# A change to a kernel

A Trainium2 kernel in raw Bass. Each change is traced through the code before it is run; then its result is given, and at the end why.

## The inputs

From the reference program:

~~~python
D_MODEL = 1024
BATCH = 1
SEQ = 1024
DEPTH = 2
DEC_BATCH = 8
DEC_SEQ = 1
PAST_LEN = 8192
PAGE_SIZE = 128
N_MIXERS = 2
N_DN_LAYERS = (DEPTH + 1) // 2
N_S5_LAYERS = DEPTH // 2
DN_QK_HEADS = 8
DN_V_HEADS = 16
DN_HEAD_K = 128
DN_HEAD_V = 128
DN_KEY_DIM = DN_QK_HEADS * DN_HEAD_K
DN_VAL_DIM = DN_V_HEADS * DN_HEAD_V
DN_CONV_DIM = 2 * DN_KEY_DIM + DN_VAL_DIM
DN_CONV_W = 4
DN_CHUNK = 64
DN_IN_DIM = DN_CONV_DIM + DN_VAL_DIM + 2 * DN_V_HEADS
S5_GROUP = 16
S5_GROUPS = D_MODEL // S5_GROUP
S5_STATE = 64
FFN_HIDDEN = -(-(8 * D_MODEL) // (3 * 256)) * 256
EPS = 1e-6
kernel_name = 'hybrid_gdn_s5_decoder_step'
~~~

The reference program's inputs, by name, type and shape:

~~~text
x_prompt: float32 [1, 1024, 1024]
x_sample: float32 [8, 1, 1024]
state_dn_ssm: float32 [1, 8, 16, 128, 128]
state_dn_conv: float32 [1, 8, 3, 4096]
state_s5_re: float32 [1, 8, 64, 64]
state_s5_im: float32 [1, 8, 64, 64]
norm_mix_g: float32 [2, 1024]
norm_ffn_g: float32 [2, 1024]
final_norm_g: float32 [1024]
w_dn_in: float32 [1, 1024, 6176]
dn_conv_w: float32 [1, 4, 4096]
dn_a_log: float32 [1, 16]
dn_dt_bias: float32 [1, 16]
dn_norm_g: float32 [1, 128]
w_dn_out: float32 [1, 2048, 1024]
s5_a_re: float32 [1, 64, 64]
s5_a_im: float32 [1, 64, 64]
s5_log_dt: float32 [1, 64]
s5_b_re: float32 [1, 64, 64, 16]
s5_b_im: float32 [1, 64, 64, 16]
s5_c_re: float32 [1, 64, 16, 64]
s5_c_im: float32 [1, 64, 16, 64]
s5_d: float32 [1, 1024]
w_s5_glu: float32 [1, 1024, 2048]
w_ffn_in: float32 [2, 1024, 5632]
w_ffn_out: float32 [2, 2816, 1024]
~~~

## The kernel

This version passes the check below. Parts that the changes do not touch are left out, as marked.

~~~python
import math
from contextlib import ExitStack
import itertools
import numpy as np
import concourse.bass as bass
from concourse import mybir
F32 = mybir.dt.float32
F32R = mybir.dt.float32r
ALU = mybir.AluOpType
AF = mybir.ActivationFunctionType
P = 128
D = 1024
KT = D // P
T = 1024
B = 8
N = T + B
NC3 = 3
NB = N // NC3
# ... lines 19 to 22 left out
UW = KT * P
# ... lines 24 to 28 left out
NBLK = T // STEP
G16 = 16
NPAIR = 32
PQ = 4
SR = NPAIR // PQ
XC = NBLK + 1 + B
UC = XC + B
# ... lines 36 to 38 left out
def build(nc, dr, plan):
    ctx = ExitStack()
    with ctx:
# ... lines 42 to 47 left out
        hhi = sb("hhi", [P, KT, N], F32R, hc)
        hlo = sb("hlo", [P, KT, N], F32R, hc)
# ... lines 50 to 53 left out
        whi = sb("whi", [P, 2, UW], F32R)
        wlo = sb("wlo", [P, 2, UW], F32R)
# ... lines 56 to 58 left out
        ps = ctx.enter_context(nc.psum_tensor("ps", [P, 8, 512], F32))
# ... lines 60 to 90 left out
        sems = {"PE": sem("pe_steps"), "ACT": sem("act_steps"), "DVE": sem("dve_steps"), "POOL": sem("pool_steps")}
        class Eng:
# ... lines 93 to 97 left out
            def go(self, ins, *names):
                ins.then_inc(sems[self.who], 1)
                self.n += 1
                for name in names:
                    if name is not None:
                        plan[(self.who, self.pfx + name)] = self.n
                return ins
# ... lines 105 to 108 left out
            def after(self, who, name):
                value = plan.get((who, self.pfx + name))
                if value is None:
                    plan["missing"].add((who, self.pfx + name))
                    value = 1
                self.until(who, value)
# ... lines 115 to 121 left out
            def mark(self):
                self.do(nc.scalar.activation(eps_t[:, 1:2], eps_t[:, 0:1], AF.Copy), "marked")
            def end(self):
                plan[(self.who, self.pfx + "end")] = self.n
            def bank(self, name):
                b = plan.get(("bank", self.pfx + name))
                if b is None:
                    plan["missing"].add(("bank", self.pfx + name))
                    b = 0
                return b
            def meet(self):
                for who in sems:
                    value = plan.get((who, self.pfx + "end"), 0)
# ... lines 135 to 138 left out
        for ph, per, cnt in (("prolog", 1, 1), ("mix", UNITS_MIX, HQK), ("ffn0", UNITS_FFN, FT // 2),
                             ("glu", UNITS_GLU, KT), ("ffn1", UNITS_FFN, FT // 2)):
# ... lines 141 to 159 left out
        stream += list(range(unit_base["glu"][0], unit_base["ffn1"][0])) + ffn_units("ffn1")
        place = {u: k for k, u in enumerate(stream)}
        glu0 = place[unit_base["glu"][0]]
        assert sorted(stream) == list(range(N_UNITS))
        def blk(n):
            return slice(n * NB, (n + 1) * NB)
        def unit(ph, i, u):
            base, per = unit_base[ph]
            return base + i * per + u
        def wait_weights(p, u):
            p.e.wait_ge(w_split, place[u] + 1)
            return place[u] % 2
        def project(p, u, bank, name, ready=None):
            s = wait_weights(p, u)
            for n in range(NC3):
                if ready is not None:
                    ready(n)
                out = ps[:, bank(n), 0:NB]
                k = 0
                for kt in range(KT):
                    w_h = whi[:, s, kt * P:(kt + 1) * P]
                    w_l = wlo[:, s, kt * P:(kt + 1) * P]
                    for w, r in ((w_h, hhi), (w_h, hlo), (w_l, hhi)):
                        ins = nc.tensor.matmul(out, w, r[:, kt, blk(n)], start=k == 0, stop=k == 3 * KT - 1)
                        k += 1
                p.go(ins, f"{name}{n}")
            plan[("PE", f"unit{u}")] = p.n
        def project_pair(p, units, banks, names, ready):
            at = [wait_weights(p, u) for u in units]
            for n in range(NC3):
                ready(n)
                for u, s, bank, name in zip(units, at, banks, names):
                    out = ps[:, bank(n), 0:NB]
                    k = 0
                    for kt in range(KT):
                        w_h = whi[:, s, kt * P:(kt + 1) * P]
                        w_l = wlo[:, s, kt * P:(kt + 1) * P]
                        for w, r in ((w_h, hhi), (w_h, hlo), (w_l, hhi)):
                            ins = nc.tensor.matmul(out, w, r[:, kt, blk(n)], start=k == 0, stop=k == 3 * KT - 1)
                            k += 1
                    p.go(ins, f"{name}{n}")
                    plan[("PE", f"unit{u}")] = p.n
        def project_out(p, u, half, rhi, rlo, bank):
            s = wait_weights(p, u)
            for mm in range(4):
                m = 4 * half + mm
                for n in range(NC3):
                    out = ps[:, bank(m, n), 0:NB]
                    k = 0
                    for kt in range(2):
                        c = kt * 512 + mm * P
                        for w, r in ((whi, rhi), (whi, rlo), (wlo, rhi)):
                            ins = nc.tensor.matmul(out, w[:, s, c:c + P], r[:, kt, blk(n)], start=k == 0, stop=k == 5)
                            k += 1
                    p.go(ins, f"out{m}.{n}")
            plan[("PE", f"unit{u}")] = p.n
        def add_out(v):
            for m in range(KT):
                for n in range(NC3):
                    v.after("PE", f"out{m}.{n}")
                    v.do(nc.vector.tensor_tensor(x[:, m, blk(n)], ps[:, 3 * (m % 2) + n, 0:NB], x[:, m, blk(n)], ALU.add), f"x{m}.{n}")
        LOGEXP = "natural_log_exp_and_others"
        RING = 6
        def ring(buf, k):
            return buf[:, :, :].rearrange("p a n -> p (a n)")[:, k % RING * NB:(k % RING + 1) * NB]
        def square_by(n, kt, last=False):
# ... lines 226 to 228 left out
        def sums(p, n, bank, last=False):
            w = "f" if last else ""
            b = bank("ACT", w + f"ln{n}")
            for kt in range(KT):
                p.after(square_by(n, kt, last), w + f"sq{n}.{kt}")
                p.go(nc.tensor.matmul(ps[:, b, 0:NB], ones[:, :], ring(nsq, KT * n + kt), start=kt == 0, stop=kt == KT - 1), w + f"ss{n}.{kt}")
        def square(e, n, kt, ready=None, last=False):
# ... lines 236 to 241 left out
            if e.who == "ACT":
                e.go(nc.scalar.activation(ring(nsq, k), x[:, kt, blk(n)], AF.Square), w + f"sq{n}.{kt}")
            else:
                e.go(nc.vector.tensor_tensor(ring(nsq, k), x[:, kt, blk(n)], x[:, kt, blk(n)], ALU.mult), w + f"sq{n}.{kt}")
        def root(a, n, last=False):
            w = "f" if last else ""
            a.after("PE", w + f"ss{n}.{KT - 1}")
            a.do(nc.scalar.activation(nr[:, blk(n)], ps[:, a.bank(w + f"ln{n}"), 0:NB], AF.Ln, bias=eps_t[:, 0:1], scale=1.0 / D), w + f"ln{n}")
            a.do(nc.scalar.activation(nr[:, blk(n)], nr[:, blk(n)], AF.Exp, scale=-0.5), w + f"rms{n}")
        def norm_blocks_act(a, ready=None):
            nc.scalar.preload_act_table_set(LOGEXP)
            mine = [(n, kt) for n in range(NC3) for kt in range(KT) if square_by(n, kt) == "ACT"]
            ahead = [s for s in mine if KT * s[0] + s[1] < KT + RING]
            rest = mine[len(ahead):]
            for n, kt in ahead:
                square(a, n, kt, ready)
            for n in range(NC3):
                root(a, n)
                for kt in range(KT):
                    a.after("DVE", f"h{n}.{kt}")
                    a.go(nc.scalar.activation(hhi[:, kt, blk(n)], ring(nh, KT * n + kt), AF.Copy), f"hi{n}.{kt}")
                    if rest and (n == 0 or kt < 2):
                        square(a, *rest.pop(0), ready)
        def norm_blocks_dve(v, gi, ready=None):
# ... lines 266 to 271 left out
            for k in range(NC3 * KT + 2):
                n, kt = divmod(k, KT)
                if n < NC3:
                    if k >= RING:
                        v.after("DVE", f"lo{(k - RING) // KT}.{(k - RING) % KT}")
                    v.after("ACT", f"rms{n}")
                    v.go(V.scalar_tensor_tensor(ring(nh, k), x[:, kt, blk(n)], gains[:, gi, kt:kt + 1], nr[:, blk(n)], ALU.mult, ALU.mult), f"h{n}.{kt}")
                if k >= 2:
                    n, kt = divmod(k - 2, KT)
                    v.after("ACT", f"hi{n}.{kt}")
                    v.go(V.tensor_tensor(hlo[:, kt, blk(n)], ring(nh, k - 2), hhi[:, kt, blk(n)].bitcast(F32), ALU.subtract), f"lo{n}.{kt}")
        def normed(p, n):
            p.after("DVE", f"lo{n}.{KT - 1}")
# ... lines 285 to 337 left out
        def pro_pe(p):
            p.e.wait_ge(const_ready, 1)
            def low_bank(who, name):
                plan[("bank", p.pfx + name)] = int(name[-1])
# ... lines 342 to 344 left out
            project(p, unit("prolog", 0, 0), lambda n: 3 + n, "ba", lambda n: normed(p, n))
# ... lines 346 to 352 left out
            p.go(nc.tensor.matmul(ps[:, 1, 0:128], bst[:, 6, 256:384], upin[:, :], start=True, stop=True), "row")
# ... lines 354 to 357 left out
        def pro_act(a):
            a.e.wait_ge(const_ready, 1)
            norm_blocks_act(a, lambda n, kt: a.e.wait_ge(in_x[n], 16) if kt == 0 or (n, kt) == (1, 4) else None)
            for n in range(NC3):
                a.after("PE", f"ba{n}")
                a.do(nc.scalar.activation(ba[:, blk(n)], ps[:, 3 + n, 0:NB], AF.Copy), "ba")
# ... lines 364 to 371 left out
            a.go(nc.scalar.activation(bst[:, 6, 0:128], ps[:, 1, 0:128], AF.Copy))
# ... lines 373 to 380 left out
        def pro_dve(v):
# ... lines 382 to 403 left out
            flat = lambda a_: a_.rearrange("p c h -> p (c h)")
# ... lines 405 to 474 left out
        def zone(a_):
            return slice(Z * a_, Z * a_ + Z)
        def of_p(r=slice(0, P)):
            return ps[r, LP, 0:4 * Z].rearrange("p (j n) -> p j n", n=Z)
        def of_ty(r=slice(0, P)):
# ... lines 480 to 484 left out
        def f4(a_):
            return a_.rearrange("p a b -> p (a b)")
        def gate_cols(q):
            return slice(QCH * CH * q, QCH * CH * (q + 1)) if q < NQ else slice(T, N)
        def gate_buf(w):
            return gsq[:, :, 0:w] if w > B else gsq[:, :, QCH * CH:]
        def chunk(q, c):
            return slice((QCH * q + c) * CH, (QCH * q + c + 1) * CH)
# ... lines 493 to 499 left out
        def mix_pe(p):
# ... lines 501 to 503 left out
            def use(b, who, name):
# ... lines 505 to 507 left out
                plan[("bank", p.pfx + name)] = b
                return b
            def take(who, name):
                nonlocal dense
                dense += 1
                b = DENSE[(dense - 1) % 7]
                if b in free:
                    free[b] = base + dense / 100
                return use(b, who, name)
# ... lines 517 to 520 left out
            def dense_steps(i, t):
                u = unit("mix", i, t)
                s = wait_weights(p, u)
                for n in range(NC3):
                    b = take("ACT", f"{i}.cv{t}.{n}" if t < 4 else f"{i}.z{t - 4}.{n}")
                    k = 0
                    for kt in range(KT):
                        w_h = whi[:, s, kt * P:(kt + 1) * P]
                        w_l = wlo[:, s, kt * P:(kt + 1) * P]
                        for w, r in ((w_h, hhi), (w_h, hlo), (w_l, hhi)):
                            ins = nc.tensor.matmul(ps[:, b, 0:NB], w, r[:, kt, blk(n)], start=k == 0, stop=k == 3 * KT - 1)
# ... lines 532 to 535 left out
                    if n == NC3 - 1:
                        plan[("PE", f"unit{u}")] = p.n
                    yield
            def gate(g, w, bank=take):
# ... lines 540 to 542 left out
            def norm(i, j):
                p.after("DVE", f"{i}.sq{j}")
                for n in range(NC3):
                    b = take("ACT", f"{i}.ln{j}.{n}")
                    p.go(nc.tensor.matmul(ps[:, b, 0:NB], ones[:, :], sqr[j][:, blk(n)], start=True, stop=True), f"{i}.nk{j}.{n}")
# ... lines 548 to 598 left out
            def out_piece(e, m, n, bank):
                u = unit("mix", e, 6 + m // 4)
# ... lines 601 to 604 left out
                for kt in range(2):
                    c = kt * 512 + (m % 4) * P
                    for w, r in ((whi, ohi), (whi, olo), (wlo, ohi)):
                        ins = nc.tensor.matmul(ps[:, b, 0:NB], w[:, s, c:c + P], r[:, kt, blk(n)], start=k == 0, stop=k == 5)
                        k += 1
                p.go(ins, f"{e}.out{m}.{n}")
                if n == NC3 - 1:
                    plan[("PE", f"unit{u}")] = p.n
# ... lines 613 to 705 left out
            for i in range(HQK):
                e = i - 1
                dense, base = (0 if i else 2), i * NQ * SLOTS - 1
                for k, _ in enumerate(dense_steps(i, 0)):
# ... lines 710 to 713 left out
                for k, _ in enumerate(dense_steps(i, 1)):
# ... lines 715 to 726 left out
                gram(i, 0, take)
# ... lines 728 to 738 left out
            for k in range(8):
                chain(e, NQ - 1, k)
                out_piece(e, k, 0, take)
            gate(f"{e}.{NQ - 1}.", QCH * CH)
            for n in (1, 2):
                for m in range(KT):
                    out_piece(e, m, n, take)
        def mix_act(a):
            A = nc.scalar
            def evac(i, t):
# ... lines 749 to 753 left out
                for n in range(NC3):
                    a.after("PE", g + f"c{t}.{n}")
                    src = ps[:, a.bank(g + f"cv{t}.{n}"), 0:NB]
                    a.go(A.activation(pre[:, t % 2, 3 + n * NB:3 + (n + 1) * NB], src, AF.Copy), g + f"pre{t}")
                    a.go(A.activation(qkv[:, t, blk(n)], src, AF.Copy, scale=cw[:, i, t, 3:4]), g + f"cv{t}.{n}", g + f"cv{t}")
# ... lines 759 to 761 left out
            def root(i, j):
                g = f"{i}."
                for n in range(NC3):
                    a.after("PE", g + f"nk{j}.{n}")
                    a.go(A.activation(sqr[j][:, blk(n)], ps[:, a.bank(g + f"ln{j}.{n}"), 0:NB], AF.Ln, bias=eps_t[:, 0:1]), g + f"ln{j}.{n}")
# ... lines 767 to 772 left out
            def gate_hi(g, cols, free):
# ... lines 774 to 776 left out
                a.go(A.activation(ohi[:, :, cols], qkv[:, 2:4, cols], AF.Copy), g + "ohi")
# ... lines 778 to 781 left out
            def spread_t(i, q):
                g = f"{i}.{q}."
                a.after("DVE", g + "TY4")
                for z in range(2):
                    a.go(A.activation(TOP[zone(z), :, zone(z)], TY[q % 2][zone(z), :, 0:Z], AF.Copy), g + "TOP")
            def spread_y(i, q, zones):
                for z in zones:
                    a.go(A.activation(YY[q % 2][zone(z), :, zone(z)], TY[q % 2][zone(z), :, Z:2 * Z], AF.Copy), f"{i}.{q}.YD")
            def fifth(i, q):
                g = f"{i}.{q}."
                a.after("PE", g + "PY5")
                a.go(A.activation(TOP[zone(1), :, 0:Z], of_ty(zone(1))[:, :, 0:Z], AF.Copy), g + "T5")
                for z in (2, 0):
                    a.go(A.activation(YY[q % 2][zone(z), :, zone(z + 1)], of_ty(zone(z))[:, :, Z:2 * Z], AF.Copy), g + "Y5")
            def chain(i, q, k):
# ... lines 797 to 799 left out
                if k % 4 == 1:
# ... lines 801 to 803 left out
                    for h in range(2):
                        a.go(A.activation(vnew[:, h], ps[:, CB, 256 + h * P:256 + (h + 1) * P], AF.Copy, scale=tg[:, 0, h, cc:cc + 1]), g + f"vn{c}")
                elif k % 4 == 2:
                    a.after("PE", g + f"o{c}")
                    a.go(A.activation(qkv[:, 2:4, chunk(q, c)], ps[:, CB, 0:256].rearrange("p (h n) -> p h n", h=2), AF.Copy), g + f"o{c}")
            def slot(i, q, s):
# ... lines 810 to 825 left out
                if s == 8 and h is not None:
# ... lines 827 to 830 left out
                    a.go(A.activation(drt, ps[0:B, a.bank(f"{i}.drow{h}"), 0:P], AF.Copy), f"{i}.drow{h}")
# ... lines 832 to 836 left out
                if s == 11:
                    a.after("PE", g + "vT")
                    a.go(A.activation(f4(VB), ps[:, a.bank(g + "vb"), :], AF.Copy), g + "vb")
# ... lines 840 to 853 left out
            for i in range(HQK):
# ... lines 855 to 886 left out
                for t in range(2):
                    for n in range(NC3):
                        a.after("PE", g + f"c{4 + t}.{n}")
                        a.go(A.activation(zb[:, t, blk(n)], ps[:, a.bank(g + f"z{t}.{n}"), 0:NB], AF.Silu), g + f"z{t}.{n}")
                A.preload_act_table_set(LOGEXP)
                for q in range(NQ):
                    gq = f"{i}.{q}."
                    for l in range(1, 7):
                        slot(i, q, 2 * (l - 1))
                        a.after("PE", gq + f"P{l}")
                        if l < 6:
                            if l > 1:
                                a.after("PE", gq + f"PY{l - 1}")
                            a.go(A.activation(PP, of_p(), AF.Copy), gq + f"P{l}")
                        else:
                            a.go(A.activation(PP6[H:P], ps[H:P, LP, 0:4 * H].rearrange("p (j n) -> p j n", n=H), AF.Copy), gq + "P6")
# ... lines 903 to 917 left out
        def mix_dve(v):
# ... lines 919 to 1036 left out
            def add_x(e, m, n):
                v.after("PE", f"{e}.out{m}.{n}")
                v.go(V.tensor_tensor(x[:, m, blk(n)], ps[:, v.bank(f"{e}.x{m}.{n}"), 0:NB], x[:, m, blk(n)], ALU.add), f"{e}.x{m}.{n}")
# ... lines 1040 to 1177 left out
        def rotation(p):
            held = [None] * 8
            turn = 0
            def take(who, name):
                nonlocal turn
                b = turn % 8
                if held[b] is not None:
                    p.after(*held[b])
                held[b] = (who, name)
                plan[("bank", p.pfx + name)] = b
                turn += 1
                return b
            return take
        def ffn_pe(ph):
            def body(p):
                take = rotation(p)
                sums(p, 0, take)
                sums(p, 1, take)
                def block_ready(n):
                    if n == 1:
                        sums(p, 2, take)
                    normed(p, n)
                for f in range(NF + 1):
                    if f < NF:
                        if f == 0:
                            project_pair(p, (unit(ph, 0, 0), unit(ph, 0, 1)), (lambda n: take("ACT", f"sg0.0.{n}"), lambda n: take("DVE", f"ab0.0.{n}")), ("g0.0.", "u0.0."), block_ready)
                        for j in range(1 if f == 0 else 0, 2):
                            project(p, unit(ph, f, 2 * j), lambda n: take("ACT", f"sg{f}.{j}.{n}"), f"g{f}.{j}.")
                            if ph == "ffn0" and j == 0 and 0 <= f - 3 < SR:
                                table_pe(p, f - 3, take)
                            project(p, unit(ph, f, 2 * j + 1), lambda n: take("DVE", f"ab{f}.{j}.{n}"), f"u{f}.{j}.")
                    if f >= 1:
                        e = f - 1
                        p.after("DVE", f"alo{e}.1.{NC3 - 1}")
                        def piece(m, n):
                            s = wait_weights(p, unit(ph, e, 4 + m // 4))
                            out = ps[:, take("DVE", f"x{e}.{m}.{n}"), 0:NB]
                            q = 0
                            for kt in range(2):
                                c = kt * 512 + m % 4 * P
                                for w, r in ((whi, ahi), (whi, alo), (wlo, ahi)):
                                    ins = nc.tensor.matmul(out, w[:, s, c:c + P], r[:, e % 2, kt, blk(n)], start=q == 0, stop=q == 5)
                                    q += 1
                            p.go(ins, f"out{e}.{m}.{n}")
                            if n == NC3 - 1:
                                plan[("PE", f"unit{unit(ph, e, 4 + m // 4)}")] = p.n
                        if f == NF:
                            for n in range(NC3):
                                for m in range(KT):
                                    piece(m, n)
                                if n:
                                    sums(p, n - 1, take, True)
                            sums(p, NC3 - 1, take, True)
# ... lines 1231 to 1235 left out
        def store_y(a, n, k0, k1):
            a.after("DVE", f"y{n}.{k1 - 1}")
            nc.scalar.dma_start(dr["y"][:, k0:k1, blk(n)], x[:, k0:k1, blk(n)]).then_inc(out_y, 16)
        def ffn_act(ph):
            def body(a):
                norm_blocks_act(a)
                for f in range(NF + 1):
                    if ph == "ffn0":
                        table_act_start(a, f)
                    if f < NF:
                        if f >= 2:
                            a.after("PE", f"out{f - 2}.{KT - 1}.{NC3 - 1}")
                        for j in range(2):
                            for n in range(NC3):
                                a.after("PE", f"g{f}.{j}.{n}")
                                if f >= 1:
                                    a.after("DVE", f"ab{f - 1}.{j}.{n}")
                                a.go(nc.scalar.activation(sg[:, j, blk(n)], ps[:, a.bank(f"sg{f}.{j}.{n}"), 0:NB], AF.Silu), f"sg{f}.{j}.{n}")
# ... lines 1254 to 1258 left out
                            for n in range(NC3):
                                a.after("DVE", f"ab{f}.{j}.{n}")
                                a.go(nc.scalar.activation(ahi[:, f % 2, j, blk(n)], ab[:, j, blk(n)], AF.Copy), f"ahi{f}.{j}.{n}")
# ... lines 1262 to 1284 left out
        def ffn_dve(ph):
            def body(v):
                V = nc.vector
                norm_blocks_dve(v, 1 if ph == "ffn0" else 3)
                def low(f, j, n):
                    v.after("ACT", f"ahi{f}.{j}.{n}")
                    v.go(V.tensor_tensor(alo[:, f % 2, j, blk(n)], ab[:, j, blk(n)], ahi[:, f % 2, j, blk(n)].bitcast(F32), ALU.subtract), f"alo{f}.{j}.{n}")
# ... lines 1292 to 1294 left out
                for f in range(NF + 1):
                    if f < NF:
# ... lines 1297 to 1303 left out
                        for j in range(2):
                            for n in range(NC3):
                                v.after("PE", f"u{f}.{j}.{n}")
                                v.after("ACT", f"sg{f}.{j}.{n}")
                                v.go(V.tensor_tensor(ab[:, j, blk(n)], ps[:, v.bank(f"ab{f}.{j}.{n}"), 0:NB], sg[:, j, blk(n)], ALU.mult), f"ab{f}.{j}.{n}")
# ... lines 1309 to 1318 left out
                    if f >= 1:
                        e = f - 1
                        ends = f == NF
                        for m, n in ([(m, n) for n in range(NC3) for m in range(KT)] if ends else [(m, n) for m in range(KT) for n in range(NC3)]):
                            v.after("PE", f"out{e}.{m}.{n}")
                            v.go(V.tensor_tensor(x[:, m, blk(n)], ps[:, v.bank(f"x{e}.{m}.{n}"), 0:NB], x[:, m, blk(n)], ALU.add), f"x{e}.{m}.{n}")
# ... lines 1325 to 1327 left out
                if ph == "ffn1":
                    for n in range(NC3):
                        v.after("ACT", f"frms{n}")
                        for kt in range(KT):
                            v.after("DVE", f"x{NF - 1}.{kt}.{n}")
                            v.go(V.scalar_tensor_tensor(x[:, kt, blk(n)], x[:, kt, blk(n)], gains[:, 4, kt:kt + 1], nr[:, blk(n)], ALU.mult, ALU.mult), f"y{n}.{kt}")
# ... lines 1334 to 1336 left out
        ab = sb("ab", [P, 2, N])
        n_sq, n_r, n_h = sg, sb("n_r", [P, N]), ab
        rf = {"sg": sg, "ab": ab}
# ... lines 1340 to 1362 left out
        TCP, TWT = 2 * PQ * 9 * G16, 2 * PQ * P
        TABW = TCP + TWT + 2 * PQ * P
# ... lines 1365 to 1367 left out
        uu = [s_(f"uu{k}", [P, 2 * PQ, UC]) for k in range(3)]
        xp = [s_(f"xp{k}", [P, 2, PQ, XC]) for k in range(2)]
        ee0 = s_("ee0", [P, 2, PQ, NBLK])
        vv = s_("vv", [P, 2, PQ, UC])
# ... lines 1372 to 1375 left out
        yg = s_("yg", [P, 2 * PQ, XC])
        s5c.close()
        EEW, HSW = 2 * PQ * NBLK, STEP * UC
# ... lines 1379 to 1382 left out
        wtl = [t_[:, 0:TWT].rearrange("p (a q n) -> p a q n", a=2, q=PQ) for t_ in tabs5]
        cpl = [t_[:, TWT:TWT + TCP].rearrange("p (a q k c) -> p a q k c", a=2, q=PQ, c=G16) for t_ in tabs5]
        htl = [t_[:, TCP + TWT:TABW].rearrange("p (g n) -> p g n", n=P) for t_ in tabs5]
        yl = ab[:, :, :].rearrange("p a n -> p (a n)")[:, 0:STEP * XC]
        yl3 = yl.rearrange("p (j n) -> p j n", n=XC)
# ... lines 1388 to 1391 left out
        keep_u = nc.dram_tensor("keep_u", (SR, P, STEP, UC), F32, kind="Internal").ap()
        keep_y = nc.dram_tensor("keep_y", (SR, P, STEP, XC), F32, kind="Internal").ap()
        keep_ht = keep_tab[:, :, TCP + TWT:TABW].rearrange("r (c j) (q g n) -> r j g c q n", j=STEP, g=2, n=P)
        KP = (STEP - 1) * G16
        def rnd(a_, r):
            return a_[..., r * PQ:(r + 1) * PQ]
        def table_dve(v, f):
            V = nc.vector
            C1, C2, C3 = 6.28125, 0.0019350051879882812, 2 * math.pi - 6.28125 - 0.0019350051879882812
            if f == 0:
                for dst, shift in ((3, 0.0), (4, math.pi / 2)):
                    yield v.spend(190, V.tensor_scalar(R(5), R(2), 1.0 / (2 * math.pi), shift / (2 * math.pi), ALU.mult, ALU.add))
# ... lines 1404 to 1408 left out
                    yield v.spend(190, V.tensor_scalar(R(6), R(6), shift, math.pi * (1 - 1e-7), ALU.add, ALU.min))
                    yield v.spend(190, V.tensor_scalar(R(dst), R(6), -math.pi * (1 - 1e-7), None, ALU.max), "red")
# ... lines 1411 to 1474 left out
            if 0 <= r < SR:
# ... lines 1476 to 1488 left out
                for g2 in range(2):
                    h = slice(64 * g2, 64 * g2 + 64)
                    yield v.spend(224, V.tensor_copy(bbd[h, :, :, G16 * g2:G16 * g2 + G16], bbq[h]))
                c4 = [cq[:, c].unsqueeze(2).to_broadcast([P, PQ, 9, G16]) for c in range(2)]
                l4 = [rnd(lam[:, c], r).rearrange("p k q -> p q k").unsqueeze(3).to_broadcast([P, PQ, 9, G16]) for c in range(2)]
                fl = lambda a_: a_.rearrange("p q k c -> p (q k c)")
# ... lines 1495 to 1526 left out
        def table_pe(p, r, take):
            p.after("DVE", f"bp{r}")
            for c in range(2):
                b = take("ACT", f"wt{r}.{c}")
                for pi in range(PQ):
                    ins = nc.tensor.transpose(ps[:, b, pi * P:(pi + 1) * P], bp[:, c, pi].rearrange("p a b -> p (a b)"), ident[:, :])
                p.go(ins, f"wt{r}.{c}")
            b = take("ACT", f"kk{r}")
            for pi in range(PQ):
                for c in range(2):
                    ins = nc.tensor.matmul(ps[0:32, b, pi * P:(pi + 1) * P], bbd[:, c, pi], cp[:, c, pi, 0:STEP].rearrange("p a b -> p (a b)"), start=c == 0, stop=c == 1)
            p.go(ins, f"K{r}")
        def table_act_start(a, f):
            A = nc.scalar
            r = f - 4
            if 0 <= r < SR:
                a.after("DVE", f"dd{r}")
                for j in range(STEP):
                    for g2 in range(2):
                        A.dma_start(keep_ht[r, j, g2], kk[G16 * g2:G16 * g2 + G16, :, KP - G16 * j:KP - G16 * j + P]).then_inc(kk_kept, 16)
# ... lines 1547 to 1552 left out
        def table_act_drain(a, r):
# ... lines 1554 to 1559 left out
            for c in range(2):
                a.after("PE", f"wt{r}.{c}")
                a.go(A.activation(wt[:, c].rearrange("p a b -> p (a b)"), ps[:, a.bank(f"wt{r}.{c}"), :], AF.Copy), f"wt{r}.{c}")
            a.after("PE", f"K{r}")
            a.do(A.activation(kk[:, :, KP:KP + P], ps[0:32, a.bank(f"kk{r}"), :].rearrange("p (q n) -> p q n", n=P), AF.Copy), f"kk{r}")
# ... lines 1565 to 1567 left out
        def s5_tables(s, r):
            sp = s.e
            if r >= 4:
                s.after("PE", f"y{r - 2}.1")
                s.after("DVE", f"xp{r - 2}")
# ... lines 1573 to 1588 left out
        def s5_sync(s, more_weights):
            sp = s.e
            s.begin("s5", 0)
            def inputs(r):
# ... lines 1593 to 1595 left out
                sp.dma_start(uu[r % 3][:, :, :], keep_u[r].rearrange("(g c) j n -> (c j) g n", c=G16)).then_inc(uu_in[r], 16)
            def samples(r):
                if r >= 2:
                    s.after("PE", f"y{r - 2}.1")
                    s.after("DVE", f"xp{r - 2}")
                    s.after("POOL", f"sto{r - 2}")
                sp.dma_start(xp[r % 2][:, :, :, NBLK + 1:XC], dr["s5i"][r]).then_inc(xp_in[r], 16)
# ... lines 1603 to 1605 left out
            for who in ("PE", "ACT", "DVE"):
                s.until(who, plan.get((who, "ffn00.end"), 1))
# ... lines 1608 to 1616 left out
            s.after("POOL", "zero")
# ... lines 1618 to 1624 left out
            for r in range(SR):
# ... lines 1626 to 1631 left out
                s.after("ACT", f"ge{r}")
                for j in range(STEP):
                    sp.dma_start(keep_y[r].rearrange("(g c) j n -> j c g n", c=G16)[j], yg[G16 * j:G16 * (j + 1), :, :]).then_inc(y_store, 16)
# ... lines 1635 to 1638 left out
                s.after("POOL", f"sto{r}")
                sp.dma_start(dr["s5o"][r], sto[r % 2][:, :, :, :]).then_inc(s5_out[r % 2], 16)
                if r:
                    s.after("ACT", f"hi{r - 1}")
                    s.after("POOL", f"lo{r - 1}")
                sp.wait_ge(y_store, 16 * STEP * (r + 1))
                sp.dma_start(yl, keep_y[r].rearrange("p j n -> p (j n)")).then_inc(y_in, 16)
        def s5_pool(g):
            G = nc.gpsimd
            g.begin("s5", 0)
            for who in ("PE", "ACT", "DVE"):
                g.until(who, plan.get((who, "ffn00.end"), 1))
# ... lines 1651 to 1653 left out
            g.e.wait_ge(kk_kept, 32 * STEP * SR)
            for o in range(2):
                g.go(G.memset(xp[o][:, :, :, 0], 0.0), "zero")
            for r in range(SR):
                o = r % 2
                lr, li = (rnd(lam[:, c, 1], r).unsqueeze(2).to_broadcast([P, PQ, B]) for c in range(2))
                sr, si = xp[o][:, 0, :, NBLK + 1:XC], xp[o][:, 1, :, NBLK + 1:XC]
                g.after("ACT", f"vv{r}")
                g.e.wait_ge(xp_in[r], 16)
                if r >= 2:
                    g.e.wait_ge(s5_out[o], 16 * (r // 2))
                for c, (m0, m1, o_) in enumerate(((sr, si, ALU.subtract), (si, sr, ALU.add))):
                    g.do(G.tensor_tensor(sml[:, 0], m0, lr, ALU.mult))
                    g.do(G.tensor_tensor(sml[:, 1], m1, li, ALU.mult))
                    g.do(G.tensor_tensor(sml[:, 0], sml[:, 0], sml[:, 1], o_))
                    g.do(G.tensor_tensor(sto[o][:, c, :, 1:1 + B], sml[:, 0], vv[:, c, :, XC:UC], ALU.add), f"smp{r}")
                g.after("DVE", f"xp{r}")
                for c in range(2):
                    g.do(G.tensor_copy(sto[o][:, c, :, 0], xp[o][:, c, :, NBLK]), f"sto{r}")
                if r:
                    g.after("ACT", f"hi{r - 1}")
                    low_y(g, G, r - 1)
            g.end()
        def low_y(e, E, r):
            yt = yl3[:, :, 0:NBLK].rearrange("p j c -> p c j")
            lt = hlo[:, r, 0:T].rearrange("p (c j) -> p c j", j=STEP)
            ht_ = hhi[:, r, 0:T].bitcast(F32).rearrange("p (c j) -> p c j", j=STEP)
            e.go(E.tensor_tensor(lt, yt, ht_, ALU.subtract))
            e.do(E.tensor_tensor(hlo[:, r, T:N], yl3[:, 0, NBLK + 1:XC], hhi[:, r, T:N].bitcast(F32), ALU.subtract), f"lo{r}")
        def s5_dve(v):
            V = nc.vector
            for k in range(2):
                v.go(V.memset(hs[k][:, :, NBLK:UC], 0.0), "hz")
            def scaled(kt):
                if kt >= 2:
                    v.e.wait_ge(u_store[kt - 2], 16)
                else:
                    v.after("DVE", "hz")
                ho = hs[kt % 2]
                i0 = x[:, kt, 0:T].rearrange("p (c j) -> p c j", j=STEP)
                i1 = n_r[:, 0:T].rearrange("p (c j) -> p c j", j=STEP)
                v.go(V.scalar_tensor_tensor(ho[:, :, 0:NBLK].rearrange("p j c -> p c j"), i0, gains[:, 2, kt:kt + 1], i1, ALU.mult, ALU.mult))
                v.go(V.scalar_tensor_tensor(ho[:, 0, NBLK + 1:XC], x[:, kt, T:N], gains[:, 2, kt:kt + 1], n_r[:, T:N], ALU.mult, ALU.mult))
                v.go(V.scalar_tensor_tensor(ho[:, STEP - 1, XC:UC], x[:, kt, T:N], gains[:, 2, kt:kt + 1], n_r[:, T:N], ALU.mult, ALU.mult), f"hs{kt}")
            for kt in range(5):
                scaled(kt)
            for r in range(SR):
                o = r % 2
                v.after("ACT", f"vv{r}")
                v.e.wait_ge(tab_in[r], 32)
                vr, vi = vv[:, 0, :, 0:NBLK], vv[:, 1, :, 0:NBLK]
                er, ei = ees5[r][:, 0], ees5[r][:, 1]
                v.go(V.tensor_tensor(r1[:, 0], vr, er, ALU.mult))
                v.go(V.tensor_tensor(r2[:, 0], vi, ei, ALU.mult), f"m{r}.0")
                v.go(V.tensor_tensor(r1[:, 1], vi, er, ALU.mult))
                v.go(V.tensor_tensor(r2[:, 1], vr, ei, ALU.mult), f"m{r}.1")
                v.after("DVE", f"m{r}.0")
                v.go(V.tensor_tensor(r1[:, 0], r1[:, 0], r2[:, 0], ALU.add), f"s{r}.0")
                v.after("DVE", f"m{r}.1")
                v.go(V.tensor_tensor(r1[:, 1], r1[:, 1], r2[:, 1], ALU.subtract), f"s{r}.1")
                for c in range(2):
                    v.after("DVE", f"s{r}.{c}")
                    for pi in range(PQ):
                        m8 = R(19)[:, r * PQ + pi:r * PQ + pi + 1].to_broadcast([P, NBLK])
                        v.go(V.tensor_tensor_scan(r1[:, c, pi], m8, r1[:, c, pi], 0.0, ALU.mult, ALU.add), f"scan{r}.{c}")
                if r >= 2:
                    v.after("PE", f"y{r - 2}.1")
                    v.after("POOL", f"sto{r - 2}")
                xr, xi = xp[o][:, 0, :, 1:NBLK + 1], xp[o][:, 1, :, 1:NBLK + 1]
                v.after("DVE", f"scan{r}.0")
                v.go(V.tensor_tensor(xr, r1[:, 0], er, ALU.mult))
                v.go(V.tensor_tensor(r2[:, 1], r1[:, 0], ei, ALU.mult), f"b{r}.0")
                v.after("DVE", f"scan{r}.1")
                v.go(V.tensor_tensor(xi, r1[:, 1], er, ALU.mult))
                v.go(V.tensor_tensor(r2[:, 0], r1[:, 1], ei, ALU.mult), f"b{r}.1")
                v.after("DVE", f"b{r}.1")
                v.go(V.tensor_tensor(xi, xi, r2[:, 1], ALU.add))
                v.go(V.tensor_tensor(xr, xr, r2[:, 0], ALU.subtract), f"xp{r}")
                for kt in ((5, 6), (7,))[r] if r < 2 else ():
                    scaled(kt)
# ... lines 1734 to 1750 stand in the diff
                p.e.wait_ge(tab_in[r], 32)
                p.e.wait_ge(xp_in[r], 16)
# ... lines 1753 to 1773 stand in the diff
                o = r % 2
                if r:
                    a.after("DVE", f"s{r - 1}.1")
# ... lines 1777 to 1793 stand in the diff
                a.go(A.activation(hhi[:, r, 0:T].rearrange("p (c j) -> p c j", j=STEP), yt, AF.Copy))
                a.do(A.activation(hhi[:, r, T:N], yl3[:, 0, NBLK + 1:XC], AF.Copy), f"hi{r}")
            inner(0)
            for r in range(SR):
                if r + 1 < SR:
                    inner(r + 1)
                outer(r)
                if r:
                    high(r - 1)
# ... lines 1803 to 1809 stand in the diff
                if free[b] is not None:
                    p.after(*free[b])
# ... lines 1812 to 1822 stand in the diff
                    if m >= 1:
                        a.after("DVE", f"ab{m - 1}.{n}")
                    a.go(nc.scalar.activation(rf["sg"][:, 0, blk(n)], ps[:, k % 8, 0:NB], AF.Sigmoid), f"sig{m}.{n}")
                    k += 1
# ... lines 1827 to 1833 stand in the diff
                    if m >= 1:
                        v.after("DVE", f"x{m - 1}.{n}")
                    v.go(V.tensor_tensor(rf["ab"][:, 0, blk(n)], ps[:, k % 8, 0:NB], rf["sg"][:, 0, blk(n)], ALU.mult), f"ab{m}.{n}")
                    k += 1
                k += 3
                for n in range(NC3):
                    v.after("DVE", f"ab{m}.{n}")
                    v.go(V.tensor_tensor(x[:, m, blk(n)], x[:, m, blk(n)], rf["ab"][:, 0, blk(n)], ALU.add), f"x{m}.{n}")
        PH = [("prolog", 1), ("mix", 1), ("ffn0", 1), ("s5", 1), ("glu", 1), ("ffn1", 1)]
        nothing = lambda e: None
        base_nrm = (nsq, nr, nh)
        block = ctx.enter_context(nc.Block())
        def program(who, eng, table):
            nonlocal nsq, nr, nh
            E = Eng(who, eng)
            for ph, cnt in PH:
                if ph == "prolog":
                    nsq, nr, nh = base_nrm
                else:
                    nsq, nr, nh = n_sq, n_r, n_h
                for i in range(cnt):
                    E.begin(ph, i)
                    table[ph](E)
                    E.end()
                    E.meet()
        @block.sync
        def _(sp):
            for k, (dst, src) in enumerate(((gains, "gains"), (alog, "alog"), (cw, "cw"), (ng, "ng"), (par, "par"))):
                sp.dma_start(dst[tuple([slice(None)] * len(dst.shape))], dr[src]).then_inc(in_par, 16)
            sp.dma_start(dskip[:, :, :], dr["d"].rearrange("(q m) k -> m k q", m=32), allow_slow_non_contiguous=True).then_inc(in_par, 16)
            for n in range(NC3):
                sp.dma_start(x[:, :, blk(n)], dr["x"][:, :, blk(n)]).then_inc(in_x[n], 16)
            def weights(k0, k1):
                for k in range(k0, k1):
                    if k >= 2:
                        sp.wait_ge(w_split, k - 1)
                    sp.dma_start(wraw[:, k % 2, :], dr["w"][stream[k]]).then_inc(w_loaded[k % 2], 16)
            E = Eng("SP", sp)
            E.begin("mix", 0)
            done = 0
            for i in range(HQK + 1):
                k = 4 if i == 0 else place[unit("mix", 0, 5)] + 5 if i == 1 else place[unit("mix", i - 2, 7)] + 3
                weights(done, k)
                done = k
                mix_rows(E, i)
            weights(done, glu0)
            S = Eng("SP", sp)
            s5_early(S)
            weights(glu0, glu0 + 2)
            s5_sync(S, lambda: weights(glu0 + 2, glu0 + 4))
            weights(glu0 + 4, N_UNITS)
        @block.gpsimd
        def _(pool):
            G = nc.gpsimd
            G.memset(ones[:, :], 1.0)
            G.memset(wtick[:, :], 0.0)
            G.memset(eps_t[:, 0:1], EPS).then_inc(const_ready, 1)
            G.memset(incl[:, :], 3.0e38)
            G.memset(wide, 1.0).then_inc(const_ready, 1)
            pool.wait_ge(const_ready, 2)
            def select(out, in_, pattern, base, cm, op=ALU.is_ge, fill=0.0):
                return G.affine_select(out=out, in_=in_, compare_op=op, fill=fill, base=base, pattern=pattern, channel_multiplier=cm)
            select(ident[:, :], ones[:, :], [[-1, P]], 0, 1, ALU.is_equal)
            select(upin[:, :], ones[:, :], [[1, P]], 0, -1)
            select(incl[:, :], incl[:, :], [[1, P]], 0, -1, fill=-30000.0)
            select(slow[:, :], ones[:, :], [[-1, P]], -1, 1).then_inc(const_ready, 1)
            for l in range(LV):
                m = wide[:, l].rearrange("p (a t b) -> p a t b", t=2, b=1 << l)
                G.memset(m[:, :, 0, :], 0.0).then_inc(const_ready, 1) if l == 0 else G.memset(m[:, :, 0, :], 0.0).then_inc(lev_done, 1)
            pool.wait_ge(const_ready, 4)
            pool.wait_ge(lev_done, LV - 1)
            for l in range(LV):
                s = 1 << l
                m = wide[:, l].rearrange("p (a t b) -> p a t b", t=2, b=s)[:, :, 1, :]
                select(m, m, [[-2 * s, P // (2 * s)], [0, s]], 0, 1).then_inc(lev_done, 1)
                pool.wait_ge(lev_done, LV - 1 + 2 * l + 1)
                select(m, m, [[2 * s, P // (2 * s)], [0, s]], s - 1, -1).then_inc(lev_done, 1)
            pool.wait_ge(lev_done, 3 * LV - 1)
            done = 3 * LV - 1
            for z in range(4):
# ... lines 1914 to 1925 left out
            def split(k0, k1):
                for k in range(k0, k1):
                    slot = k % 2
                    pool.wait_ge(w_loaded[slot], 16 * (k // 2 + 1))
                    if k >= 2:
                        pool.wait_ge(sems["PE"], plan.get(("PE", f"unit{stream[k - 2]}"), 1))
                    G.tensor_tensor(wtick[:, 1:2], wtick[:, 0:1], wtick[:, 0:1], ALU.add)
                    G.tensor_copy(whi[:, slot, :], wraw[:, slot, :]).then_inc(w_hi, 1)
                    pool.wait_ge(w_hi, k + 1)
                    G.tensor_tensor(wlo[:, slot, :], wraw[:, slot, :], whi[:, slot, :].bitcast(F32), ALU.subtract).then_inc(w_split, 1)
            split(0, glu0 + 2)
            s5_pool(Eng("POOL", pool))
            split(glu0 + 2, N_UNITS)
        act_t = {"prolog": pro_act, "mix": mix_act, "ffn0": ffn_act("ffn0"), "s5": s5_act, "glu": glu_act, "ffn1": ffn_act("ffn1")}
        dve_t = {"prolog": pro_dve, "mix": mix_dve, "ffn0": ffn_dve("ffn0"), "s5": s5_dve, "glu": glu_dve, "ffn1": ffn_dve("ffn1")}
        pe_t = {"prolog": pro_pe, "mix": mix_pe, "ffn0": ffn_pe("ffn0"), "s5": s5_pe, "glu": glu_pe, "ffn1": ffn_pe("ffn1")}
# ... lines 1942 to 1959 left out
def program(nc, plan):
    ins, outs = _shapes()
# ... lines 1962 to 1964 left out
    build(nc, dr, plan)
def kernel(**inp):
    import concourse.bacc as _bacc
    from concourse.bass_utils import run_bass_kernel_spmd as _run
    I = {k: np.asarray(v) for k, v in inp.items()}
    A = {}
# ... lines 1971 to 2020 left out
    plan = {}
    for _ in range(2):
        plan["missing"] = set()
        nc = _bacc.Bacc("TRN2", target_bir_lowering=False, num_devices=1)
        program(nc, plan)
    assert not plan["missing"], plan["missing"]
# ... lines 2027 to 2046 left out
~~~

## The check

Each version is built for the chip and then run in the instruction-level simulator with its race detector on. The run must end, and the outputs must be finite and agree with the reference within bounds. A version can fail by a data race, a semaphore race, a deadlock, NaN or inf, wrong values, a read of memory that it has not written, or a refusal by the build. The simulator fills memory that was never written with NaN and refuses most reads of bytes that still belong to an earlier tile.

## Change 1, to the kernel above

~~~diff
--- before.py
+++ after.py
@@ -1734,17 +1734,22 @@
                 v.after("DVE", f"xp{r}")
             v.after("ACT", f"hi{SR - 1}")
             low_y(v, V, SR - 1)
+        def glu_bank(j, n):
+            return (3 * j + n + 6) % 8
         def s5_pe(p):
             def inner(r):
                 p.e.wait_ge(wt_in[r], 16)
                 p.e.wait_ge(uu_in[r], 16)
                 if r:
                     p.after("ACT", f"vv{r - 1}")
+                if r >= 2:
+                    p.after("ACT", f"ge{r - 2}")
                 for c in range(2):
                     for pi in range(PQ):
                         for g2 in range(2):
                             h = slice(64 * g2, 64 * g2 + 64)
-                            ins = nc.tensor.matmul(ps[h, 2 * c + pi // 3, (pi % 3) * UC:(pi % 3 + 1) * UC], wtl[r][:, c, pi, h], uu[r % 3][:, 2 * pi + g2, :], start=True, stop=True)
+                            b, k = (c, pi) if pi < 3 else (2, c)
+                            ins = nc.tensor.matmul(ps[h, b, k * UC:(k + 1) * UC], wtl[r][:, c, pi, h], uu[r % 3][:, 2 * pi + g2, :], start=True, stop=True)
                     p.go(ins, f"vv{r}.{c}")
             def outer(r):
                 o = r % 2
@@ -1753,21 +1758,51 @@
                 p.after("DVE", f"xp{r}")
                 if r:
                     p.after("ACT", f"ge{r - 1}")
-                acc = lambda g2, pi: ps[:, 4 + 2 * g2 + pi // 3, (pi % 3) * XC:(pi % 3 + 1) * XC]
-                for pi in range(PQ):
+                acc = lambda g2, pi: ps[:, 3 + g2, pi * XC:(pi + 1) * XC] if pi < 3 else ps[:, 2, 2 * UC:2 * UC + XC] if g2 else ps[:, 5, 0:XC]
+                def state(pi, c, g2):
+                    h = slice(64 * g2, 64 * g2 + 64)
+                    nc.tensor.matmul(acc(g2, pi), cpl[r][h, c, pi, 1:9].rearrange("p k c -> p (k c)"), xp[o][h, c, pi, :], start=c == 0, stop=False)
+                def lags(pi, g2):
+                    g = 2 * pi + g2
+                    p.go(nc.tensor.matmul(acc(g2, pi), htl[r][:, g, :], uu[r % 3][:, g, 0:XC], start=False, stop=True), f"y{r}.{g2}", f"z{r}" if pi == 3 else None)
+                for pi in range(3):
                     for c in range(2):
                         for g2 in range(2):
-                            h = slice(64 * g2, 64 * g2 + 64)
-                            nc.tensor.matmul(acc(g2, pi), cpl[r][h, c, pi, 1:9].rearrange("p k c -> p (k c)"), xp[o][h, c, pi, :], start=c == 0, stop=False)
+                            state(pi, c, g2)
                     for g2 in range(2):
-                        g = 2 * pi + g2
-                        ins = nc.tensor.matmul(acc(g2, pi), htl[r][:, g, :], uu[r % 3][:, g, 0:XC], start=False, stop=True)
-                        p.go(ins, f"y{r}.{g2}")
+                        lags(pi, g2)
+                for g2 in range(2):
+                    if g2 and r + 1 < SR:
+                        p.after("ACT", f"vv{r + 1}")
+                    for c in range(2):
+                        state(3, c, g2)
+                    lags(3, g2)
+            def ahead(j, n, kts):
+                s = wait_weights(p, unit("glu", 0, j))
+                for kt in kts:
+                    p.after("ACT", f"hi{kt}")
+                    p.after("POOL", f"lo{kt}")
+                    w_h = whi[:, s, kt * P:(kt + 1) * P]
+                    w_l = wlo[:, s, kt * P:(kt + 1) * P]
+                    for q, (w, a_) in enumerate(((w_h, hhi), (w_h, hlo), (w_l, hhi))):
+                        ins = nc.tensor.matmul(ps[:, glu_bank(j, n), 0:NB], w, a_[:, kt, blk(n)], start=kt == 0 and q == 0, stop=False)
+                p.go(ins, f"ahead{j}.{n}")
             inner(0)
             for r in range(SR):
                 if r + 1 < SR:
                     inner(r + 1)
                 outer(r)
+                if r >= 2:
+                    for n in range(2):
+                        ahead(0, n, (r - 2,))
+            for n in range(2):
+                ahead(0, n, (KT - 2,))
+            p.after("ACT", f"vv{SR - 1}")
+            ahead(0, 2, range(KT - 1))
+            for n in range(2):
+                ahead(1, n, range(KT - 1))
+            p.after("ACT", f"ge{SR - 1}")
+            ahead(1, 2, range(KT - 1))
         def s5_act(a):
             A = nc.scalar
             def inner(r):
@@ -1777,17 +1812,17 @@
                     a.after("POOL", f"smp{r - 1}")
                 for c in range(2):
                     a.after("PE", f"vv{r}.{c}")
-                    for p0, p1 in ((0, 3), (3, PQ)):
-                        a.go(A.activation(vv[:, c, p0:p1], ps[:, 2 * c + p0 // 3, 0:(p1 - p0) * UC].rearrange("p (a b) -> p a b", b=UC), AF.Copy), f"vv{r}")
+                    a.go(A.activation(vv[:, c, 0:3], ps[:, c, 0:3 * UC].rearrange("p (a b) -> p a b", b=UC), AF.Copy), f"vv{r}")
+                a.go(A.activation(vv[:, :, 3], ps[:, 2, 0:2 * UC].rearrange("p (a b) -> p a b", b=UC), AF.Copy), f"vv{r}")
             def outer(r):
                 if r:
                     a.e.wait_ge(y_store, 16 * STEP * r)
+                d4 = yg[:, :, :].rearrange("p (q g) n -> p q g n", g=2)
+                a.after("PE", f"z{r}")
                 for g2 in range(2):
-                    a.after("PE", f"y{r}.{g2}")
-                    for p0, p1 in ((0, 3), (3, PQ)):
-                        y3 = ps[:, 4 + 2 * g2 + p0 // 3, 0:(p1 - p0) * XC].rearrange("p (a b) -> p a b", b=XC)
-                        d3 = yg[:, :, :].rearrange("p (q g) n -> p q g n", g=2)[:, p0:p1, g2]
-                        a.go(A.activation(d3, y3, AF.Gelu_apprx_tanh), f"ge{r}")
+                    a.go(A.activation(d4[:, 0:3, g2], ps[:, 3 + g2, 0:3 * XC].rearrange("p (a b) -> p a b", b=XC), AF.Gelu_apprx_tanh), f"ge{r}")
+                for g2, at in enumerate((ps[:, 5, 0:XC], ps[:, 2, 2 * UC:2 * UC + XC])):
+                    a.go(A.activation(yg[:, 6 + g2], at, AF.Gelu_apprx_tanh), f"ge{r}")
             def high(r):
                 a.e.wait_ge(y_in, 16 * (r + 1))
                 yt = yl3[:, :, 0:NBLK].rearrange("p j c -> p c j")
@@ -1803,7 +1838,7 @@
             high(SR - 1)
         def glu_pe(p):
             free = [None] * 8
-            k = 0
+            k = 6
             def take(drain):
                 nonlocal k
                 b = k % 8
@@ -1812,11 +1847,22 @@
                 free[b] = drain
                 k += 1
                 return b
-            for m in range(KT):
+            kt = KT - 1
+            for j, (name, drain) in enumerate((("a", ("DVE", "ab")), ("b", ("ACT", "sig")))):
+                s = wait_weights(p, unit("glu", 0, j))
+                for n in range(NC3):
+                    out = ps[:, take((drain[0], f"{drain[1]}0.{n}")), 0:NB]
+                    w_h = whi[:, s, kt * P:(kt + 1) * P]
+                    w_l = wlo[:, s, kt * P:(kt + 1) * P]
+                    for q, (w, a_) in enumerate(((w_h, hhi), (w_h, hlo), (w_l, hhi))):
+                        ins = nc.tensor.matmul(out, w, a_[:, kt, blk(n)], start=False, stop=q == 2)
+                    p.go(ins, f"{name}0.{n}")
+                plan[("PE", f"unit{unit('glu', 0, j)}")] = p.n
+            for m in range(1, KT):
                 project(p, unit("glu", m, 0), lambda n: take(("DVE", f"ab{m}.{n}")), f"a{m}.")
                 project(p, unit("glu", m, 1), lambda n: take(("ACT", f"sig{m}.{n}")), f"b{m}.")
         def glu_act(a):
-            k = 3
+            k = 9
             for m in range(KT):
                 for n in range(NC3):
                     a.after("PE", f"b{m}.{n}")
@@ -1827,7 +1873,7 @@
                 k += 3
         def glu_dve(v):
             V = nc.vector
-            k = 0
+            k = 6
             for m in range(KT):
                 for n in range(NC3):
                     v.after("ACT", f"sig{m}.{n}")
~~~

### Trace

1. Hunks in the diff's order.
 - New `glu_bank(j, n)`: an index into `ps`.
 - `inner` on PE: a new wait on `ge{r - 2}`; outputs move to banks 0 and 1 (pairs 0 to 2) and bank 2 (pair 3).
 - `outer` on PE: sums move to banks 3, 4, 5 and the tail of bank 2; new name `z{r}`; a wait on `vv{r + 1}`.
 - `ahead`: new matmuls over `whi`, `wlo`, `hhi`, `hlo` into banks 6, 7, 0, 1, 2, 3.
 - `s5_act`: the reads of `ps` follow the new places.
 - `glu_pe`: k starts at 6, and m = 0 only adds kt = 7. `glu_act` starts at k = 9, `glu_dve` at k = 6.

2. Sizes. NB = 1032/3 = 344. From G16 = 16 and P = 128, STEP = 8, so NBLK = 128, XC = 137, UC = 145. Bank 0 or 1 holds 3·145 = 435 columns. Bank 2 holds 290 for `vv`, then 290 to 427 for a sum. Banks 3 and 4 hold 411, bank 5 holds 137. All are below 512, and no output crosses a bank.

3. Does ACT read what PE wrote? Pair 3 is written at `b, k = (2, c)`, columns c·145. ACT reads `ps[:, 2, 0:2 * UC]` as [P, 2, 145] into `vv[:, :, 3]`, after `vv{r}.1`. The gelu reads bank 3 + g2 into `d4[:, 0:3, g2]`, bank 5 into `yg[:, 6]` and bank 2 from 290 into `yg[:, 7]`, matching `acc` for g = 2·3 + g2. Shapes and places agree. `z{r}` is named twice, and the plan keeps the last, (3, 1), which is after all sums.

4. Do start flags clear a live group? The Trainium skill's PSUM page says `first_mm` clears the bits of the whole bank over the written quadrants and leaves the data. In bank 2, `inner(r+1)` uses single matmuls with start and stop, so nothing is pending there. Then `state(3, 0, 1)` starts, `state(3, 1, 1)` and `lags(3, 1)` add, and no other start to bank 2 comes between on PE. In banks 3 and 4 the group of pair 0 ends before pair 1 starts. In banks 6 and 7 the only start is kt = 0, at r = 2; kt = 1 to 6 add, and nothing else touches those banks.

5. Do different row tiles share a bank? `state` uses 64 rows, h = 0 to 63 for g2 = 0 and 64 to 127 for g2 = 1. The first goes to banks 3 and 5, the second to 4 and 2, so the two half-height tiles never meet. `inner`, with K = 128, writes bank 2 but is no different half-height row tile.

6. Bank 2 between ACT and PE, by trips.
 - r = 0: `inner(0)`, `inner(1)` after `vv0`, then `state(3, ·, 1)` after `vv1`. That name's last increment is the bank 2 copy, so the read is done.
 - r = 1: `inner(2)` waits for `vv1` and `ge0`, so the gelu read of bank 2 has ended.
 - r = 6: `inner(7)` waits for `vv6` and `ge5`; `outer(6)` waits for `ge5`, then `vv7`.
 - r = 7: no `vv` wait is printed, but `vv7` was awaited in `outer(6)`.
 Banks 3, 4 and 5 are held by `ge{r - 1}`. These collisions are shut out.

7. Does the new `vv{r + 1}` wait form a cycle? ACT runs `inner(r + 1)` before `outer(r)`. That needs PE `vv{r+1}.c`, issued before `outer(r)`, plus DVE `s{r}.1` and POOL `smp{r}`. `smp{r}` needs `vv{r}`, `xp_in[r]`, and POOL's earlier `low_y(r - 2)`, which needs `hi{r - 2}` from ACT's trip r − 1. That needs sync to finish trip r − 2, which on the printed lines needs `ge{r - 2}`, `sto{r - 2}`, `hi{r - 3}`, `lo{r - 3}`. None leads back to `outer(r)`. The prefetch distance in sync's left-out lines is not shown.

8. Does `ahead` inside the loop block? At r = 2 it waits for `hi0` and `lo0`. ACT reaches `high(0)` in trip 1; POOL does `low_y(0)` in trip 1. Both rest on `outer(1)` or earlier. At r = 7 it waits for `hi5` and `lo5`, made in trip 6. After the loop, kt = 6 waits for `hi6` and `lo6`, made in trip 7, after `outer(7)` is issued. `hi7` and DVE's `lo7` are never needed here.

9. Weights for `ahead`. `split(0, glu0 + 2)` precedes `s5_pool`, and sync loads `weights(glu0, glu0 + 2)` before `s5_sync`. Units 0 and 1 of glu fill both slots. The next split waits for `unit{...}` of the unit two places back, which `glu_pe` still records after its kt = 7 matmuls, so no slot is overwritten early.

10. The final `ahead` calls. `ahead(0, 2)` takes bank 8 % 8 = 0, `ahead(1, 0)` bank 1, `ahead(1, 1)` bank 10 % 8 = 2, `ahead(1, 2)` bank 3. The wait on `ge7` stands after bank 2 is written. The gelu reads bank 2 at 290 to 427 while `ahead(1, 1)` writes 0 to 344. Is this a race? Before it, `ahead(0, n, (KT - 2,))` has waited for ACT `hi6`. ACT's trip 7 is `outer(7)` and then `high(6)`, so `hi6` is a higher count of the same ACT semaphore than `ge7`. The PSUM page states that the ScalarE queue is strict FIFO, and each gelu increments on completion. Reaching `hi6` therefore covers `ge7`. The later wait is merely redundant, and the race closes.

11. Takeover in glu. `take` yields k = 6 to 11, banks 6, 7, 0, 1, 2, 3, equal to `glu_bank`. `start=False` adds onto bits set by `ahead`, with kt = 7 completing kt 0 to 6. The names are `a0.n` and `b0.n` as before. ACT with k = 9 reads 1, 2, 3; DVE with k = 6 reads 6, 7, 0. For m = 1, PE takes 12, 13, 14, banks 4, 5, 6, with bank 6 awaiting `ab0.0`; DVE is also at 12 after its skip of 3, ACT at 15. For m = 7, PE starts at 48 and so does DVE. `meet` orders `hi7` and `lo7` before kt = 7.

12. Other users of `y{r}.1`: it still names the last PE read of `xp`, tables and `uu`, so the refill waits hold.

13. Weighing. No fault survives. The riskiest new access is `ahead(1, 1)` into bank 2 beside the last gelu, closed by `p.after("ACT", f"hi{kt}")` with kt = 6. The remaining doubt is sync's unprinted ordering. The forecast is a pass.

Verdict before the run: it passes the check (chance of passing: 88 in 100).

### Result

The version passed the check.

## Why change 1 passed

A near version failed with a data race:

~~~text
PsumBankConflict: PSUM bank conflict (core 0): PE WRITE(ps) and the earlier PE WRITE(ps) both use PSUM bank 5, partitions 0-31, and nothing orders them: the earlier instruction is PE instruction #16530 and engine PE is only synchronized with PE instructions through #16494. PSUM collision: two Tensor Engine matmuls from different row tiles (stationary operands at SBUF partitions 0 and 64, tiling mode 64x128) write the same PSUM bank quadrant (partitions 0-127 and 0-127) without ordering. The PE array runs different row tiles of one tiling mode concurrently; on trn2 this is NRT error 1004 (PSUM_COLLISION) at 4 or more fp32 columns per matmul and silently wrong sums at 1-2 columns.
[cut]
~~~

From that version to this one:

~~~diff
--- before.py
+++ after.py
@@ -1743,4 +1743,6 @@
                 if r:
                     p.after("ACT", f"vv{r - 1}")
+                if r >= 2:
+                    p.after("ACT", f"ge{r - 2}")
                 for c in range(2):
                     for pi in range(PQ):
@@ -1757,5 +1759,5 @@
                 if r:
                     p.after("ACT", f"ge{r - 1}")
-                acc = lambda g2, pi: ps[:, 3 + g2, pi * XC:(pi + 1) * XC] if pi < 3 else ps[:, 5, g2 * XC:(g2 + 1) * XC]
+                acc = lambda g2, pi: ps[:, 3 + g2, pi * XC:(pi + 1) * XC] if pi < 3 else ps[:, 2, 2 * UC:2 * UC + XC] if g2 else ps[:, 5, 0:XC]
                 def state(pi, c, g2):
                     h = slice(64 * g2, 64 * g2 + 64)
@@ -1771,4 +1773,6 @@
                         lags(pi, g2)
                 for g2 in range(2):
+                    if g2 and r + 1 < SR:
+                        p.after("ACT", f"vv{r + 1}")
                     for c in range(2):
                         state(3, c, g2)
@@ -1818,5 +1822,6 @@
                 for g2 in range(2):
                     a.go(A.activation(d4[:, 0:3, g2], ps[:, 3 + g2, 0:3 * XC].rearrange("p (a b) -> p a b", b=XC), AF.Gelu_apprx_tanh), f"ge{r}")
-                a.go(A.activation(yg[:, 6:8], ps[:, 5, 0:2 * XC].rearrange("p (a b) -> p a b", b=XC), AF.Gelu_apprx_tanh), f"ge{r}")
+                for g2, at in enumerate((ps[:, 5, 0:XC], ps[:, 2, 2 * UC:2 * UC + XC])):
+                    a.go(A.activation(yg[:, 6 + g2], at, AF.Gelu_apprx_tanh), f"ge{r}")
             def high(r):
                 a.e.wait_ge(y_in, 16 * (r + 1))
~~~

The near version broke at pair 3, whose two sums are each begun by half-height matmuls and ended by a full-height one. `state` takes `cpl[r][h, ...]` and `xp[o][h, ...]`, so its stationary operand starts at partition 0 for g2 = 0 and 64 for g2 = 1.

The near version put both sums in bank 5, at `g2 * XC`. Its message names bank 5, stationary operands at partitions 0 and 64, and tiling mode 64x128. In the printed s5 code only `state(3, c, 0)` and `state(3, c, 1)` write bank 5 from those two row tiles, and the version that moves the second out of bank 5 passes. Disjoint columns do not help: the message, and the PSUM page, forbid different row tiles in one bank at once.

Here `acc` sends g2 = 0 to bank 5 and g2 = 1 to bank 2 at column 290, so rows 0 to 63 use banks 3 and 5 and rows 64 to 127 use banks 4 and 2.

Bank 2 is now shared with `vv`, which the added waits cover. `vv{r + 1}` ends ACT's copy before the sum is written. `ge{r - 2}` ends the gelu read before `inner(r)` writes; `vv{r - 1}` would not cover it, since ACT issues `inner(r - 1)` before `outer(r - 2)`. What happens without these waits: not run.

The trace in hindsight. Step 5 decided it: it asked whether half-height tiles meet in a bank, the near version's exact fault. Step 6 closed the cost of the move, ACT against PE in bank 2, and step 10 rightly found the last `ge7` wait redundant, because `hi6` follows `outer(7)` on ACT. Recounted: 435, 427 and 411 columns, banks 6, 7, 0 then 1, 2, 3, and k = 48 at m = 7 all hold. Step 7 left open the sync engine's unprinted lines, and step 11 leaned on `meet`, part of which is left out; the simulator run settles both for the simulator, not for the chip.

To carry over. When partial sums are repacked into fewer PSUM banks, list for each bank quadrant the partitions where the stationary operands start and the tiling mode, since row tiles 0 and 64 of one tiling mode collide there even in disjoint columns if nothing orders them; then find a wait for every other engine's read of a newly shared bank.
